# A change to a kernel

A Trainium2 kernel in raw Bass. Each change is traced through the code before it is run; then its result is given, and at the end why.

## The inputs

From the reference program:

~~~python
D_MODEL = 1024
BATCH = 1
SEQ = 512
DEPTH = 1
D_SSM = 512
SSM_GROUP = 16
N_SSM_GROUPS = D_SSM // SSM_GROUP
SSM_STATE = 64
D_ATTN = 512
HEAD_DIM = 64
N_HEADS = D_ATTN // HEAD_DIM
D_MIX = D_SSM + D_ATTN
D_IN = D_SSM + 3 * D_ATTN
MOBA_BLOCK = 256
MOBA_TOPK = 3
Q_CHUNK = 32
N_BUCKETS = 32
MAX_DISTANCE = 128
N_MEM = 256
X_HEADS = 4
X_HEAD_DIM = 128
D_X = X_HEADS * X_HEAD_DIM
D_FF = 2816
CONV_W = 3
EPS = 1e-6
NEG = -1e30
kernel_name = 'hybrid_s5_moba_memxattn_convffn'
~~~

The reference program's inputs, by name, type and shape:

~~~text
x: float32 [1, 512, 1024]
mem: float32 [1, 256, 1024]
norm_mix: float32 [1, 1024]
w_in: float32 [1, 1024, 2048]
attn_qn: float32 [1, 64]
attn_kn: float32 [1, 64]
ssm_lam_re: float32 [1, 32, 64]
ssm_lam_im: float32 [1, 32, 64]
ssm_log_step: float32 [1, 32]
ssm_b_re: float32 [1, 32, 64, 16]
ssm_b_im: float32 [1, 32, 64, 16]
ssm_c_re: float32 [1, 32, 16, 64]
ssm_c_im: float32 [1, 32, 16, 64]
ssm_d: float32 [1, 512]
ssm_w_glu: float32 [1, 512, 512]
ssm_b_glu: float32 [1, 512]
gnorm_ssm: float32 [1, 512]
gnorm_attn: float32 [1, 512]
w_out: float32 [1, 1024, 1024]
rel_bias: float32 [32, 8]
norm_xattn: float32 [1, 1024]
norm_mem: float32 [1, 1024]
x_wq: float32 [1, 1024, 512]
x_wkv: float32 [1, 1024, 1024]
x_wo: float32 [1, 512, 1024]
x_qn: float32 [1, 128]
x_kn: float32 [1, 128]
norm_ffn: float32 [1, 1024]
ffn_w_up: float32 [1, 1024, 5632]
ffn_conv_w: float32 [1, 3, 1, 5632]
ffn_conv_b: float32 [1, 5632]
ffn_w_down: float32 [1, 2816, 1024]
~~~

## The kernel

This version passes the check below. Parts that the changes do not touch are left out, as marked.

~~~python
import math
from contextlib import ExitStack
import numpy as np
import concourse.bass as bass
from concourse import mybir
T = 512
TT = T // 128
D = 1024
KD = D // 128
DS = 512
G, CG, NS = 32, 16, 64
GP = G // 2
H, HD = 8, 64
M = 256
MT = M // 128
XH, XD = 4, 128
DF = 2816
FT = DF // 128
EPS = 1e-6
NEG = -1e30
NB, MAXD = 32, 128
L = 8
NC = T // L
QG = 8
NQ = G // QG
QP = QG // 2
GAINS = [("norm_xattn", 8), ("norm_mem", 8), ("norm_ffn", 8), ("gnorm_ssm", 4),
         ("gnorm_attn", 4), ("ssm_d", 4), ("ssm_b_glu", 4), ("x_qn", 1), ("x_kn", 1),
         ("attn_qn", 1), ("attn_kn", 1)]
N_GAIN = len(GAINS) + 2
COL = {}
_at = 0
for _n, _k in GAINS:
    COL[_n] = _at
    _at += _k
NG = _at
U_SSM, U_Q, U_K, U_V, U_MK, U_MV = 0, 4, 8, 12, 16, 20
# ... lines 38 to 51 stand in the diff
TURN2 = round((2 * math.pi - TURN1) * 2 ** 22) / 2 ** 22
TURN3 = 2 * math.pi - TURN1 - TURN2
TOP = 3.141592
def bucket_table():
    t = np.zeros((NB + 1, 384), np.float32)
    half = NB // 2
    for y in range(384):
        dist = 255 - y
        if dist < 0:
            t[NB, y] = 1.0
            continue
        b = dist
        if dist >= half:
            b = min(half + int(math.log(dist / half) / math.log(MAXD / half) * (NB - half)), NB - 1)
        t[b, y] += 1.0
        t[NB - 1, y] -= 1.0
    return t
def layer(nc, A, out):
    f32, f32r = mybir.dt.float32, mybir.dt.float32r
    ALU, ACT, AX = mybir.AluOpType, mybir.ActivationFunctionType, mybir.AxisListType
    scr_u = nc.dram_tensor("scr_u", (DS, L, NC), f32).ap()
    scr_y = nc.dram_tensor("scr_y", (NQ, 128, QG, NC), f32).ap()
    scr_t = nc.dram_tensor("scr_t", (H * 384,), f32).ap()
    scr_b = nc.dram_tensor("scr_b", (128 * H * 384,), f32).ap()
    ctx = ExitStack()
    with ctx:
        def sb(name, shape, dt=f32):
            return ctx.enter_context(nc.sbuf_tensor(name, shape, dt))
        def sem(name):
            return ctx.enter_context(nc.semaphore(name))
        wring = sb("wring", [128, 4, 2, 1024], f32r)
        xs = sb("xs", [128, 2, KD, T], f32r)
        bs = sb("bs", [128, 2, 2048], f32r)
        raw = sb("raw", [128, 2, 2048])
        ident = sb("ident", [128, 128])
        ones = sb("ones", [128, 1])
# ... lines 88 to 130 left out
        mkrow = region(R0 + 4096, MT, 512)
# ... lines 132 to 137 left out
        uT = region(R1, NQ, T)
        xv = region(R1, MT, 512)
        yT = region(R0 + 5376, NQ, T)
# ... lines 141 to 159 left out
        memr = mrow.rearrange("p (t d) -> p t d", t=MT)
        ccol_flat = ccol[:, :, :].rearrange("p a b -> p (a b)")
        pb = [ctx.enter_context(nc.psum_tensor(f"pb{i}", [128, 512], f32)) for i in range(8)]
# ... lines 163 to 170 left out
        t_in = [sem(f"t_in{q}") for q in range(NQ)]
        sy_out = [sem(f"sy_out{q}") for q in range(NQ)]
        y_in = [sem(f"y_in{q}") for q in range(NQ)]
# ... lines 174 to 194 left out
        w1p_ready, ca_ready = sem("w1p_ready"), sem("ca_ready")
        ab_ready, pw_ready = sem("ab_ready"), sem("pw_ready")
        mem_ready, zz_ready = sem("mem_ready"), sem("zz_ready")
        gelu_ready, glu_in, hb_ready = sem("gelu_ready"), sem("glu_in"), sem("hb_ready")
        y2_ready, ysq_ready, ysum_ready = sem("y2_ready"), sem("ysq_ready"), sem("ysum_ready")
        ym_ready = sem("ym_ready")
        logit_ready, pv_done = sem("logit_ready"), sem("pv_done")
        rl_ready, rlrow_ready, ya_ready = sem("rl_ready"), sem("rlrow_ready"), sem("ya_ready")
        yasq_ready, yasum_ready = sem("yasq_ready"), sem("yasum_ready")
        conv_ready, gate_ready = sem("conv_ready"), sem("gate_ready")
        hff_ready, res_ready = sem("hff_ready"), sem("res_ready")
        XO_BANK, W_BANK = (0, 2, 1, 7), (0, 1, 2, 0, 3, 1, 2, 3)
        uses, fills = {}, [0] * 8
        def use(bank, name):
            uses[name] = (bank, fills[bank])
            fills[bank] += 1
        def plan():
            use(4, "nmix"); use(5, "lam")
            for b in range(4):
                use(b, f"xa{b}")
            for b in range(4):
                use(4 + b, f"xc{b}")
            use(6, "cr"); use(7, "cm"); use(4, "xb"); use(5, "par"); use(6, "relb")
            for m in range(4):
                use(m, f"u{m}")
            def four(pre):
                for i in range(4):
                    use(6 + i % 2, f"{pre}{i}")
            for p in "qkv":
                for t in range(TT):
                    use(t, f"{p}{t}")
            for q in range(NQ):
                use(4, f"w1r{q}"); use(5, f"w1i{q}"); use(6, f"ka{q}"); use(7, f"kb{q}")
                use(4, f"vr{q}"); use(5, f"vi{q}")
                if q > 0:
# ... lines 230 to 238 stand in the diff
            use(0, "mk0"); use(1, "mk1"); use(0, "mv0"); use(1, "mv1")
            use(2, "z0"); use(0, "z1"); use(1, "z2"); use(2, "z3")
            use(5, "kx0"); use(3, "kx1")
            for t in range(TT):
                for half in range(2):
                    use((2 * t + half) % 3, f"g{t}{half}")
            for t in range(TT):
                for half in range(2):
                    use((2 * t + half + 2) % 4, f"o{t}{half}")
                    use(4 + (2 * t + half) % 4, f"x2{t}{half}")
            for t in range(TT):
                use(t % 3, f"qx{t}"); use(min(t, 2), f"qxt{t}")
            for s in range(TT * XH):
                use(3 + s % 3, f"xs{s}"); use(6, f"xp{s}")
            for t in range(TT):
                use(7, f"xpv{t}"); use(XO_BANK[t], f"xo{t}")
                for half in range(2):
                    use(W_BANK[2 * t + half], f"w{t}{half}")
            for t in range(TT):
                for half in range(2):
                    use(4 + (2 * t + half) % 4, f"x3{t}{half}")
            for j in range(2 * FT):
                use(j % 4, f"f{j}")
            for b in range(8):
                use(b, f"d{b}")
        plan()
        DONE = {m: f"u{m}" for m in range(4)}
        DONE.update({U_Q + 3: "q3", U_K + 3: "k3", U_V + 3: "v3", U_MK + 3: "mk1", U_MV + 3: "mv1",
                     U_GLU: "z1", U_GLU + 1: "z3", U_OUT + 2: "g30", U_OUT + 3: "g31",
                     U_OA + 2: "o30", U_OA + 3: "o31", U_XQ + 3: "qx3", U_XO + 1: "w30", U_XO + 3: "w31"})
        DONE.update({U_UP + j: f"f{j}" for j in range(2 * FT)})
        def wait_unit(eng, u, r=0):
            if u in DONE:
                bank, n = uses[DONE[u]]
                eng.wait_ge(bank_full[bank], r + (n + 1))
            else:
                eng.wait_ge(unit_used, r * 4 + sum(v not in DONE for v in range(u + 1)))
        def fill(pe, name, r=0):
            bank, n = uses[name]
            if n > 0:
                pe.wait_ge(bank_free[bank], r + n)
            return pb[bank]
        def filled(ins, name):
            ins.then_inc(bank_full[uses[name][0]], 1)
        def read(eng, name, r=0):
            bank, n = uses[name]
            eng.wait_ge(bank_full[bank], r + (n + 1))
            return pb[bank]
        def drained(ins, name):
            ins.then_inc(bank_free[uses[name][0]], 1)
        def after_drain(eng, name, r=0):
            bank, n = uses[name]
            eng.wait_ge(bank_free[bank], r + (n + 1))
        X_DONE = TT * (H // 2 - 1)
        def pt_evac(eng, copy, s):
            if s >= 4:
                pair = s // 2 - 2
                if pair % 4 == 3:
                    read(eng, f"pv{pair // 4}")
                else:
                    eng.wait_ge(pv_done, pair + 1 - pair // 4)
            n = (s // H + 1) * 128
            p = read(eng, f"pt{s}")
            ins = copy(ptb[:, s % 4, 0:n], p[:, 0:n])
            if s != SS_AT:
                drained(ins, f"pt{s}")
            return p
# ... lines 306 to 373 left out
        def unit_gain(u):
            if U_OA <= u < U_XQ:
                return COL["gnorm_attn"] + 2 * ((u - U_OA) // 2)
# ... lines 377 to 379 left out
        def split_hi(act, u, r=0):
            if u == 0:
                act.wait_ge(first_in, 16)
            else:
                act.wait_ge(raw_in[u // 2 % 2], r * 16 + 16 * (u // 4 + 1))
            if u >= 4:
                wait_unit(act, u - 4, r)
            g = unit_gain(u)
            if g is None:
                ins = nc.scalar.activation(w_unit(u, 0), raw_unit(u), ACT.Copy)
            else:
                for k in range(2):
                    ins = nc.scalar.activation(w_unit(u, 0)[:, k, :], raw_unit(u)[:, k, :], ACT.Copy,
                                               scale=gcol[:, g + k:g + k + 1])
            ins.then_inc(hi_done, 1)
        def split_lo(dve, u, r=0):
            dve.wait_ge(hi_done, r * 4 + (u + 1))
            g = unit_gain(u)
            if g is None:
                ins = nc.vector.tensor_tensor(w_unit(u, 1), raw_unit(u), w_unit(u, 0).bitcast(f32), ALU.subtract)
            else:
                for k in range(2):
                    ins = nc.vector.scalar_tensor_tensor(
                        out=w_unit(u, 1)[:, k, :], in0=raw_unit(u)[:, k, :], scalar=gcol[:, g + k:g + k + 1],
                        in1=w_unit(u, 0)[:, k, :].bitcast(f32), op0=ALU.mult, op1=ALU.subtract)
            ins.then_inc(lo_done, 1)
# ... lines 406 to 414 left out
        EV = [("x", TT, D), ("mem", MT, D), ("q", TT * H, HD), ("k", TT * H, HD), ("mk", MT * XH, XD),
# ... lines 416 to 444 left out
        def _(sync):
# ... lines 446 to 474 left out
            for t in range(MT):
# ... lines 476 to 514 left out
            for q in range(1, NQ):
# ... lines 516 to 519 left out
            sync.wait_ge(su_out, 16 * (NQ - 1))
            u_read(slice(QG, G), u_in)
            sync.wait_ge(tab_out, 16)
            for q in range(NQ - 1):
# ... lines 524 to 528 left out
            after_drain(sync, f"vi{NQ - 1}")
# ... lines 530 to 535 left out
            y_back(NQ - 1)
            load_chunk(sync, 13)
            sync.wait_ge(zz_ready, NQ)
# ... lines 539 to 559 left out
        def _(pool):
# ... lines 561 to 684 left out
            def glu_input(q):
                pool.wait_ge(gelu_ready, q + 1)
                link(nc.gpsimd.tensor_copy(xs[:, 0, 4 + q, :], yT[:, q, :]))
                nc.gpsimd.tensor_tensor(xs[:, 1, 4 + q, :], yT[:, q, :], xs[:, 0, 4 + q, :].bitcast(f32), ALU.subtract)\
                    .then_inc(glu_in, 1)
# ... lines 690 to 693 left out
            pow_event(EVN["mk"])
# ... lines 695 to 722 left out
        def _(act):
# ... lines 724 to 745 left out
            split_hi(act, 0)
# ... lines 747 to 751 left out
            split_hi(act, 1)
# ... lines 753 to 760 left out
            split_hi(act, 2)
            split_hi(act, 3)
# ... lines 763 to 765 left out
            split_hi(act, U_Q)
# ... lines 767 to 775 left out
            act.wait_ge(mem_in, 16 * MT)
            for t in range(MT):
                row_square(act, "mem", t, memr[:, t, :])
            drained(A_(xbc, read(act, "xb")[:, :], ACT.Copy), "xb")
            split_hi(act, U_Q + 1)
# ... lines 781 to 833 left out
            split_hi(act, 6)
            weights_in(0)
            load_chunk(act, 4)
            split_hi(act, 7)
# ... lines 838 to 842 left out
            split_hi(act, 8)
            split_hi(act, 9)
            after_drain(act, "u3")
            rows("q", qk)
            split_hi(act, 10)
            inv_root("q")
            split_hi(act, 11)
# ... lines 850 to 853 left out
            split_hi(act, 12)
# ... lines 855 to 857 left out
            split_hi(act, 13)
# ... lines 859 to 861 left out
            split_hi(act, 14)
# ... lines 863 to 866 left out
            split_hi(act, 15)
            load_chunk(act, 8)
            split_hi(act, 16)
            for i in range(4):
                m_hi(i)
            split_hi(act, 17)
# ... lines 873 to 875 left out
            split_hi(act, 18)
            rows("v", vrow, (0,))
            kernels_in(3)
            for t in range(1, TT):
                rows("v", vrow, (t,))
                kt_evac(t - 1)
            split_hi(act, 19)
            kt_evac(TT - 1)
            load_chunk(act, 10)
            split_hi(act, 20)
            for q in range(3):
                gelu(q)
            split_hi(act, 21)
            def mem_rows(name, dst, t):
                c = EVC["mem"] + t
                drained(A_(dst[:, t, :], read(act, f"{name}{t}")[:, :], ACT.Copy, scale=rs[:, c:c + 1]), f"{name}{t}")
            def tile_hi(name, dst):
                A_(dst, read(act, name)[:, :].rearrange("p (a n) -> p a n", a=4), ACT.Copy).then_inc(act_hi, 1)
            def ya_square(t):
                act.wait_ge(ym_ready, 4)
                after_drain(act, f"pv{t}")
                if t >= 1:
                    act.wait_ge(yasum_ready, t)
                A_(yasq[:, :, :].rearrange("p a n -> p (a n)"), yrow[:, t, :], ACT.Square).then_inc(yasq_ready, 1)
            def ya_hi(t):
                after_drain(act, f"pv{t}")
                A_(xs[:, 0, 4:8, t * 128:(t + 1) * 128], yrow[:, t, :].rearrange("p (a n) -> p a n", a=4), ACT.Copy)\
                    .then_inc(act_hi, 1)
            def factors_in(t):
                drained(A_(yrow[:, t, :], read(act, f"rl{t}")[:, :], ACT.Copy), f"rl{t}")
            def kx_in(i):
                drained(A_(kxT[:, 2 * i:2 * i + 2, :].rearrange("p h m -> p (h m)"), read(act, f"kx{i}")[:, :],
                           ACT.Copy, scale=gcol[:, COL["x_kn"]:COL["x_kn"] + 1]), f"kx{i}")
            def probabilities(s):
                n = (s // H + 1) * 128
                if s >= 4:
                    read(act, f"pt{s - 4}")
                p = read(act, f"sc{s}")
# ... lines 914 to 939 stand in the diff
                if s in YA_AT:
# ... lines 941 to 954 stand in the diff
            ya_square(TT - 1)
            def x_hi(name, t):
                for half in range(2):
                    tile_hi(f"{name}{t}{half}", xs[:, 0, 4 * half:4 * half + 4, t * 128:(t + 1) * 128])
            def h_square(name, last_add, event, i, t):
                after_drain(act, f"{last_add}{t}1")
                row_square(act, event, i, hres[:, t, :])
            for t in range(TT):
                if t == TT - 1:
                    split_hi(act, U_XQ)
                    split_hi(act, U_XQ + 1)
                    split_hi(act, U_XQ + 2)
                h_square("x2", "o", "x2", t, t)
                if t >= 1:
                    x_hi("x2", t - 1)
            split_hi(act, U_XQ + 3)
            x_hi("x2", TT - 1)
            act.wait_ge(x2r_ready, 1)
            def qx_rows(t):
                c = EVC["x2"] + t
                drained(A_(qk[:, t, :], read(act, f"qx{t}")[:, :], ACT.Copy, scale=rs[:, c:c + 1]), f"qx{t}")
            def xo_hi(t):
                tile_hi(f"xo{t}", bs[:, 0, :].rearrange("p (a n) -> p a n", a=4)[:, :, t * 128:(t + 1) * 128])
            qx_rows(0)
            qx_rows(1)
            def x_probabilities(s):
                if s >= 2:
                    read(act, f"xp{s - 2}")
                p = read(act, f"xs{s}")
                act.wait_ge(logit_ready, TT * H + s + 1)
                drained(A_(pbuf[:, s % 2, 0:M], p[:, 0:M], ACT.Exp, bias=nmx[:, 32 + s:33 + s],
                           accum_out=lsum[:, 32 + s:33 + s]), f"xs{s}")
            x_probabilities(0)
            for s in range(TT * XH):
                if s % 2 == 1:
# ... lines 990 to 996 left out
                if s in XO_AT:
                    split_hi(act, U_XO + XO_AT.index(s))
# ... lines 999 to 1003 left out
            split_hi(act, U_UP)
            x_hi("x3", 1)
            h_square("x3", "w", "x32", 0, 2)
            split_hi(act, U_UP + 1)
            split_hi(act, U_UP + 2)
            h_square("x3", "w", "x33", 0, 3)
            split_hi(act, U_UP + 3)
            x_hi("x3", 2)
            x_hi("x3", 3)
            def up_round(i, first=False, split=None):
                for j in range(4):
# ... lines 1015 to 1019 left out
                    split_next(act, split_hi, i, j)
# ... lines 1021 to 1035 left out
            with act.Fori(0, FT // 4 - 1) as r:
                for n in range(4, 8):
                    split_hi(act, U_DOWN + n, r)
                    down_hi(n, r)
            for n in range(FT // 4 * 4, FT):
                split_hi(act, U_DOWN + n)
                down_hi(n)
        @block.vector
        def _(dve):
# ... lines 1045 to 1049 left out
            V = nc.vector
            def tt(o, a, b, op):
                return V.tensor_tensor(o, a, b, op)
            def ts(o, a, s1, s2, o1, o2):
                return V.tensor_scalar(o, a, s1, s2, o1, o2)
            def stt(o, a, s1, b, o1, o2):
                return V.scalar_tensor_tensor(out=o, in0=a, scalar=s1, in1=b, op0=o1, op1=o2)
# ... lines 1057 to 1078 left out
            def head_event(name, src, tiles, heads, pre, last=True):
                for t in tiles:
# ... lines 1081 to 1084 left out
                    else:
                        sqr = qk[:, 3, :] if name == "mk" else sqr_late
                        link(tt(sqr, src[:, t, :], src[:, t, :], ALU.mult))
                    c = EVC[name] + at * heads
                    link(V.reduce_sum(sq[:, c:c + heads], sqr.rearrange("p (h n) -> p h n", h=heads), AX.X))
# ... lines 1090 to 1098 left out
            V.memset(ones[:, :], 1.0).then_inc(ones_ok, 1)
            V.memset(quart[:, :], math.pi / 2)
            dve.wait_ge(ones_ok, 1)
            one = ones[:, 0:1].to_broadcast([128, NC])
            V.tensor_tensor_scan(kidx[:, :], one, one, -1.0, ALU.mult, ALU.add)
            V.memset(relb[NB:NB + 1, :], NEG).then_inc(relb_ok, 1)
            p = read(dve, "nmix")
            drained(V.tensor_copy(nmix[:, :], p[:, 0:KD]), "nmix")
# ... lines 1107 to 1118 left out
            def turn_step():
                link(V.tensor_scalar_mul(c(19), c(7), L / (2 * math.pi)))
                link(V.tensor_scalar_add(c(20), c(19), MAGIC))
                link(stt(c(20), c(20), MAGIC, c(19), ALU.subtract, ALU.subtract))
                link(V.tensor_scalar_add(c(21), c(20), 96.0))
                link(V.tensor_scalar_sub(c(21), c(21), 96.0))
# ... lines 1125 to 1128 left out
            def turns(step):
# ... lines 1130 to 1132 left out
                if step == 1:
                    link(tt(tc, ta, tb, ALU.add))
                    link(V.tensor_scalar_add(tc, tc, MAGIC))
# ... lines 1136 to 1143 left out
            V.tensor_copy(prow[:, 2, :].rearrange("p (b n) -> p b n", b=2),
                          lsrow[:, :].unsqueeze(2).to_broadcast([GP, 2, NS])).then_inc(step_row, 1)
            split_lo(dve, 0)
            p = read(dve, "lam")
            drained(V.tensor_copy(lam[:, :], p[:, 0:3 * GP]), "lam")
            after_drain(dve, "lam")
            V.tensor_scalar_min(c(11), lam[:, 0:GP], -1e-4).then_inc(lre_ready, 1)
            x_half_lo(0, LOW)
            x_half_lo(0, HIGH)
            split_lo(dve, 1)
# ... lines 1154 to 1158 left out
            V.reciprocal(c(12), c(12)).then_inc(den_ready, 1)
            x_half_lo(1, HIGH)
            split_lo(dve, 2)
# ... lines 1162 to 1180 left out
            split_lo(dve, 3)
# ... lines 1182 to 1184 left out
            split_lo(dve, U_Q)
            dve.wait_ge(sq_done, TT + MT)
# ... lines 1187 to 1196 left out
            split_lo(dve, 5)
            u_evac(3)
            turns(2)
            split_lo(dve, 6)
            turns(3)
            split_lo(dve, 7)
            def m_lo(i):
                p = read(dve, f"m{i}")
                dve.wait_ge(act_hi, n_hi[0] + 2)
                for j in range(2):
                    cc = COL["norm_mem"] + 2 * i + j
                    at = slice(i * 512 + j * M, i * 512 + (j + 1) * M)
                    ins = lo_of(p[:, j * M:(j + 1) * M], bs[:, 0, at], bs[:, 1, at], gcol[:, cc:cc + 1])
                drained(ins, f"m{i}")
            def scan(q):
# ... lines 1212 to 1228 left out
                for g in range(QP):
                    decay = sp[:, 6, q * QP + g:q * QP + g + 1].to_broadcast([128, NC])
                    V.tensor_tensor_scan(i1[:, g, :], decay, r1[:, g, :], 0.0, ALU.mult, ALU.add)
                    last = V.tensor_tensor_scan(r0[:, g, :], decay, i0[:, g, :], 0.0, ALU.mult, ALU.add)
# ... lines 1233 to 1249 left out
            split_lo(dve, 8)
            split_lo(dve, 9)
            head_event("q", qk, range(TT), H, "q")
            split_lo(dve, 10)
# ... lines 1254 to 1256 left out
            V.tensor_scalar_mul(hbglu[:, :], gcol[:, b:b + 4], 0.5).then_inc(hb_ready, 1)
            split_lo(dve, 11)
            root("mem", mem_ready)
            scan(1)
            split_lo(dve, 12)
            split_lo(dve, 13)
            skip_in(0)
            head_event("k", qk, (0, 1), H, "k", False)
            split_lo(dve, 14)
# ... lines 1266 to 1269 left out
            split_lo(dve, 15)
            split_lo(dve, 16)
            head_rows("k", qk, range(TT), H, HD)
            skip_in(1)
            split_lo(dve, 17)
            split_lo(dve, 18)
            scan(3)
            V.memset(bias[:, :, 0:256], 0.0).then_inc(far_zero, 1)
            split_lo(dve, 19)
            skip_in(2)
            split_lo(dve, 20)
            dve.wait_ge(far_zero, 1)
            dve.wait_ge(bias_in, 16)
            def normalise(bank, l0, heads, width, t):
                p = read(dve, bank)
                link(V.reciprocal(rl[:, 0:heads], lsum[:, l0:l0 + heads]))
                drained(tt(yrow[:, t, :].rearrange("p (h n) -> p h n", h=heads),
                           p[:, :].rearrange("p (h n) -> p h n", h=heads),
                           rl[:, 0:heads].unsqueeze(2).to_broadcast([128, heads, width]), ALU.mult), bank)
                after_drain(dve, bank)
            def tile_lo(name, hi, lo, last=True):
                ins = lo_of(read(dve, name)[:, :].rearrange("p (a n) -> p a n", a=4), hi, lo)
                drained(ins, name)
            def ya_scale(t):
                p = read(dve, f"pv{t}")
                after_drain(dve, f"rl{t}")
                drained(tt(yrow[:, t, :], p[:, :], yrow[:, t, :], ALU.mult), f"pv{t}")
            def ya_lo(t):
                at = slice(t * 128, (t + 1) * 128)
                lo_of(yrow[:, t, :].rearrange("p (a n) -> p a n", a=4), xs[:, 0, 4:8, at], xs[:, 1, 4:8, at])\
                    .then_inc(ya_ready, 1)
            def inverse_sums(t):
                after_drain(dve, f"sc{H * t + H - 1}")
                V.reciprocal(rl[:, H * t:H * t + H], lsum[:, H * t:H * t + H]).then_inc(rl_ready, 1)
            def residual(name, t, half, factor=1.0):
                o = hres[:, t, half * 512:(half + 1) * 512]
                drained(stt(o, read(dve, name)[:, :], factor, o, ALU.mult, ALU.add), name)
            def g_residual(n):
                residual(f"g{n // 2}{n % 2}", n // 2, n % 2, rs[:, EVC["ss"] + n // 2:EVC["ss"] + n // 2 + 1])
            def logits(s):
                h, n = s % H, (s // H + 1) * 128
                p = read(dve, f"sc{s}")
                V.tensor_tensor_reduce(out=p[:, 0:n], in0=p[:, 0:n], in1=bias[:, h, 512 - n:512], scale=-1.0,
# ... lines 1313 to 1328 stand in the diff
                if s > H and s % H == 2:
                    ya_scale(s // H - 1)
                if s == 5:
                    skip_in(3)
                if s in (MK_ROWS_AT, MK_ROWS_AT + 1):
                    t = s - MK_ROWS_AT
# ... lines 1335 to 1351 stand in the diff
                    if at == s:
                        g_residual(n)
                if s - 1 in SPLIT_AT:
# ... lines 1355 to 1360 stand in the diff
            for n in range(len(G_ADD_AT), 2 * TT):
                g_residual(n)
            ya_lo(TT - 1)
            p = read(dve, "sa")
            drained(V.tensor_copy(ev(sq, "ya"), p[:, 0:TT]), "sa")
            after_drain(dve, "sa")
            mean_sq("ya")
            root("ya")
            def x_lo(name, t):
                for half in range(2):
                    at = (slice(4 * half, 4 * half + 4), slice(t * 128, (t + 1) * 128))
                    tile_lo(f"{name}{t}{half}", xs[:, 0, at[0], at[1]], xs[:, 1, at[0], at[1]])
            for half in range(2):
                for t in range(TT):
                    after_drain(dve, f"g{t}{half}")
            for t in range(TT):
                for half in range(2):
                    c = EVC["ya"] + t
                    if t == TT - 1 and half == 0:
                        split_lo(dve, U_XQ)
                    residual(f"o{t}{half}", t, half, rs[:, c:c + 1])
                if t == TT - 1:
                    split_lo(dve, U_XQ + 1)
                    split_lo(dve, U_XQ + 2)
                if t >= 1:
                    x_lo("x2", t - 1)
            dve.wait_ge(sq_done, TT + MT + TT)
            mean_sq("x2")
            split_lo(dve, U_XQ + 3)
            root("x2", x2r_ready)
            x_lo("x2", TT - 1)
            def qx_event(t):
                head_event(f"qx{t}", qk, [t], XH, "qx")
            def qx_rows(t):
                head_rows(f"qx{t}", qk, [t], XH, XD)
# ... lines 1396 to 1403 left out
            def x3_mean(t):
                dve.wait_ge(sq_done, 2 * TT + MT + t + 1)
# ... lines 1406 to 1417 left out
            def row_max(s):
                p = read(dve, f"xs{s}")
                V.tensor_reduce(nmx[:, 32 + s:33 + s], p[:, 0:M], AX.X, ALU.max, negate=True)\
                    .then_inc(logit_ready, 1)
            row_max(0)
            for s in range(TT * XH):
# ... lines 1424 to 1428 left out
                if s >= 2 and s % 2 == 0:
                    xp_evac(dve, V.tensor_copy, s - 1)
# ... lines 1431 to 1438 left out
                if s - 1 in XO_AT:
                    split_lo(dve, U_XO + XO_AT.index(s - 1))
# ... lines 1441 to 1444 left out
            xp_evac(dve, V.tensor_copy, TT * XH - 1)
# ... lines 1446 to 1453 left out
            split_lo(dve, U_UP)
            x_lo("x3", 1)
            x3_mean(2)
            split_lo(dve, U_UP + 1)
            w_residual(3)
            x3_rows(2)
            split_lo(dve, U_UP + 2)
            x3_mean(3)
            split_lo(dve, U_UP + 3)
# ... lines 1463 to 1466 left out
            def up_round(i):
                for j in range(4):
# ... lines 1469 to 1475 left out
                    split_next(dve, split_lo, i, j)
# ... lines 1477 to 1492 left out
            with dve.Fori(0, FT // 4 - 1) as r:
                for n in range(4, 8):
                    split_lo(dve, U_DOWN + n, r)
                    down_lo(n, r)
            for n in range(FT // 4 * 4, FT):
                split_lo(dve, U_DOWN + n)
# ... lines 1499 to 1504 left out
        def _(pe):
# ... lines 1506 to 1509 left out
            def used(ins, u):
                if u in DONE:
                    filled(ins, DONE[u])
                else:
                    ins.then_inc(unit_used, 1)
            def cols_unit(u, kts, xhi, bank_names, halfway=None):
                pe.wait_ge(lo_done, u + 1)
                wh, wl = w_unit(u, 0), w_unit(u, 1)
                for i, name in enumerate(bank_names):
# ... lines 1519 to 1524 left out
                    filled(last, name)
            def rows_tile(u, u0, units, act_tile, t, tiles, name):
# ... lines 1527 to 1529 left out
                p = fill(pe, name) if j == 0 else pb[uses[name][0]]
# ... lines 1531 to 1534 left out
                if j == units - 1:
                    filled(last, name)
# ... lines 1537 to 1546 left out
            def mk_tile(n):
                rows_tile(U_MK + n // MT, U_MK, 4, m_tile, n % MT, MT, f"mk{n % MT}")
            def mv_tile(n):
                rows_tile(U_MV + n // MT, U_MV, 4, m_tile, n % MT, MT, f"mv{n % MT}")
            pe.wait_ge(ident_ok, 1)
            def x_transposes(t):
                pe.wait_ge(x_in[t], 16)
                half, name = t // 2, f"x{'ac'[t // 2]}"
                for d in range(KD):
                    p = pb[4 * half + d // 2]
# ... lines 1557 to 1560 left out
                    if t % 2 == 1 and d % 2 == 1:
                        filled(last, f"{name}{d // 2}")
            def u_half(u, half):
# ... lines 1564 to 1566 left out
                at, p = slice(half * 256, half * 256 + 256), pb[uses[f"u{u}"][0]]
# ... lines 1568 to 1572 left out
                if half == 1:
                    filled(last, f"u{u}")
            pe.wait_ge(nrow_in, 16)
            p = fill(pe, "nmix")
            filled(tr(p[:, 0:KD], nrow[:, :]), "nmix")
            for i in range(12):
                mm(pb[7][:, 0:128], ident[:, :], ident[:, :])
# ... lines 1580 to 1585 left out
            filled(last, "lam")
# ... lines 1587 to 1593 left out
            def token_factors(name, event):
                p = fill(pe, name)
                for t in range(TT):
                    cc = EVC[event] + t
                    last = mm(p[:, t * 128:(t + 1) * 128], rs[:, cc:cc + 1].to_broadcast([128, 128]), ident[:, :])
                filled(last, name)
            u_unit(2)
            pe.wait_ge(c_in, 16 * 4)
            for i, name in enumerate(("cr", "cm")):
# ... lines 1603 to 1605 left out
                filled(last, name)
# ... lines 1607 to 1615 left out
            filled(tr(p[:, 152:240], crow[:, 1, :]), "par")
# ... lines 1617 to 1619 left out
            filled(mm(p[0:H, 0:384], relb[:, :], qk[0:NB + 1, 3, 0:384]), "relb")
            def m_transposes(i):
                if i == 0:
                    pe.wait_ge(mem_in, 16 * MT)
# ... lines 1624 to 1627 left out
                filled(last, f"m{i}")
            def weights_in(q):
                pe.wait_ge(w1p_ready, q + 1)
                for i, n in enumerate("ri"):
# ... lines 1632 to 1634 left out
                    filled(last, f"w1{n}{q}")
            def kernels_in(q):
                pe.wait_ge(ca_ready, q + 1)
                p = [fill(pe, f"k{n}{q}") for n in "ab"]
                for a in range(QP):
                    at = slice(a * (L + 1) * CG, a * (L + 1) * CG + L * CG)
                    for part in range(2):
                        for b in range(2):
# ... lines 1643 to 1645 left out
                            if a == QP - 1 and part == 1:
                                filled(last, f"k{'ab'[b]}{q}")
            def states_in(q):
# ... lines 1649 to 1651 left out
                for i, n in enumerate("ri"):
# ... lines 1653 to 1658 left out
                    filled(last, f"v{n}{q}")
            def outputs(q, a):
# ... lines 1661 to 1666 left out
                p = [pb[uses[f"y{n}{q}"][0]] for n in "eo"]
# ... lines 1668 to 1671 left out
                for part in range(2):
                    for b in range(2):
# ... lines 1674 to 1676 left out
                        if a == QP - 1 and part == 1:
                            filled(last, f"y{'eo'[b]}{q}")
            def head_transposes(pre, base, src, t):
# ... lines 1680 to 1683 left out
                filled(last, f"{pre}{t}")
# ... lines 1685 to 1730 left out
            def scores(s):
                t, j = s // H, s % H // 2
                p = [fill(pe, f"sc{s + b}") for b in range(2)]
                for a in range(t + 1):
                    for b in range(2):
# ... lines 1736 to 1738 left out
                        if a == t:
                            filled(last, f"sc{s + b}")
            def prob_transposes(pre, sc, s, tiles, ring, last_of_fill=True):
                after_drain(pe, f"{sc}{s}")
                p = fill(pe, f"{pre}{s}")
                for a in range(tiles):
                    last = tr(p[:, a * 128:(a + 1) * 128], pbuf[:, s % ring, a * 128:(a + 1) * 128])
                if last_of_fill:
                    filled(last, f"{pre}{s}")
            def values(s):
                t, j = s // H, s % H // 2
                after_drain(pe, f"pt{s}")
                after_drain(pe, f"pt{s + 1}")
                p = fill(pe, f"pv{t}") if j == 0 else pb[uses[f"pv{t}"][0]]
                for a in range(t + 1):
                    for b in range(2):
                        at = (s % H + b) * HD
                        last = mm(p[b * HD:(b + 1) * HD, j * 128:(j + 1) * 128], vrow[:, a, at:at + HD],
                                  ptb[:, (s + b) % 4, a * 128:(a + 1) * 128], a == 0, a == t)
                if j == H // 2 - 1:
                    filled(last, f"pv{t}")
                else:
                    last.then_inc(pv_done, 1)
            def factors(t):
                pe.wait_ge(rlrow_ready, t + 1)
                p = fill(pe, f"rl{t}")
                for j in range(4):
                    last = tr(p[:, j * 128:(j + 1) * 128], yrow[:, t, j * 128:(j + 1) * 128])
                filled(last, f"rl{t}")
            def x_values(s):
                t, h = s // XH, s % XH
                after_drain(pe, f"xp{s}")
                p = fill(pe, f"xpv{t}") if h == 0 else pb[uses[f"xpv{t}"][0]]
                for a in range(MT):
                    last = mm(p[:, h * XD:(h + 1) * XD], ptb[:, s % 2, a * 128:(a + 1) * 128],
                              xv[:, a, h * XD:(h + 1) * XD], a == 0, a == MT - 1)
                if h == XH - 1:
                    filled(last, f"xpv{t}")
                else:
                    last.then_inc(pv_done, 1)
            NMK = 2 * TT + MT
            def glu_half(m, half):
                u, at = U_GLU + m // 2, slice(m % 2 * 128, m % 2 * 128 + 128)
                pe.wait_ge(lo_done, u + 1)
                p = pb[uses[f"z{m}"][0]] if half else fill(pe, f"z{m}")
                for k in (2 * half, 2 * half + 1):
                    last = mm3(p[:, :], w_unit(u, 0)[:, k, at], w_unit(u, 1)[:, k, at], xs[:, 0, 4 + k, :],
                               xs[:, 1, 4 + k, :], k == 0, k == 3)
                if half == 1:
                    filled(last, f"z{m}")
            def piece(t, u, j, half, units, act_tile, name):
                if t == 0:
                    pe.wait_ge(lo_done, u + 1)
                p = fill(pe, name(t, half)) if j == 0 else pb[uses[name(t, half)][0]]
                for k in range(2):
                    kk = 2 * j + k
                    last = mm3(p[:, :], act_tile(0, kk, t), act_tile(1, kk, t), w_unit(u, 0)[:, k, :],
                               w_unit(u, 1)[:, k, :], kk == 0, kk == 2 * units - 1)
                if j == units - 1:
                    filled(last, name(t, half))
                elif t == TT - 1:
                    last.then_inc(unit_used, 1)
            def sout_piece(t, i):
                if t == 0:
                    pe.wait_ge(ym_ready, 4 if i >= 2 else 2)
                piece(t, U_OUT + i, i // 2, i % 2, 2, x_tile, lambda t, half: f"g{t}{half}")
            def tile_transposes(name, src):
                p = fill(pe, name)
                for a in range(4):
                    last = tr(p[:, a * 128:(a + 1) * 128], src[:, a * 128:(a + 1) * 128])
                filled(last, name)
            def kx_transposes(i):
                pe.wait_ge(xn_ready, NMK)
                p = fill(pe, f"kx{i}")
                for h in range(2):
                    for t in range(MT):
                        last = tr(p[:, h * M + t * 128:h * M + (t + 1) * 128],
                                  mkrow[:, t, (2 * i + h) * XD:(2 * i + h + 1) * XD])
                filled(last, f"kx{i}")
            for t in range(TT):
                after_drain(pe, f"qt{t}")
                after_drain(pe, f"kt{t}")
            scores(0)
            for a in range(QP):
                outputs(3, a)
# ... lines 1824 to 1854 stand in the diff
            factors(TT - 1)
            def out_piece(t, i):
                piece(t, U_OA + i, i // 2, i % 2, 2, lambda part, k, t: x_tile(part, 4 + k, t), lambda t, half: f"o{t}{half}")
            def xq_piece(t, i):
                piece(t, U_XQ + i, i, 0, 4, x_tile, lambda t, half: f"qx{t}")
            def xo_piece(t, i):
                piece(t, U_XO + i, i % 2, i // 2, 2, o_tile, lambda t, half: f"w{t}{half}")
            def h_transposes(name, t, src):
                for half in range(2):
                    tile_transposes(f"{name}{t}{half}", src[:, half * 512:(half + 1) * 512])
            def x2_transposes(t):
                after_drain(pe, f"o{t}0")
                after_drain(pe, f"o{t}1")
                h_transposes("x2", t, hres[:, t, :])
            for t in range(TT):
                if t == 1:
                    pe.wait_ge(yasum_ready, TT)
                    p = fill(pe, "sa")
                    for i in range(TT):
                        last = mm(p[:, i:i + 1], yasum[:, i, :], ones[:, 0:1])
                    filled(last, "sa")
                pe.wait_ge(ya_ready, t + 1)
                for i in range(4):
                    out_piece(t, i)
                if t >= 1:
                    x2_transposes(t - 1)
            def x2_ready(t):
                after_drain(pe, f"x2{t}0")
                after_drain(pe, f"x2{t}1")
            for t in range(2):
                x2_ready(t)
                for i in range(4):
                    xq_piece(t, i)
                if t == 0:
                    x2_transposes(TT - 1)
            def qx_transposes(t):
                pe.wait_ge(xn_ready, NMK + t + 1)
                tile_transposes(f"qxt{t}", qk[:, t, :])
            def x_scores(s):
# ... lines 1894 to 1897 left out
                filled(mm(p[:, 0:M], qT[:, h, t * 128:(t + 1) * 128], kxT[:, h, :]), f"xs{s}")
# ... lines 1899 to 1914 left out
            for s in range(TT * XH):
# ... lines 1916 to 1927 left out
                prob_transposes("xp", "xs", s, MT, 2)
# ... lines 1929 to 1944 left out
            def up_half(k, half):
# ... lines 1946 to 1949 left out
                p = pb[uses[f"f{k}"][0]]
# ... lines 1951 to 1953 left out
                if half == 1:
                    filled(last, f"f{k}")
# ... lines 1956 to 1963 left out
            with pe.Fori(1, FT // 2) as i:
                for j in range(4):
# ... lines 1966 to 1970 left out
                    filled(last, f"f{j}")
            def down_unit(n, r=0):
# ... lines 1973 to 1975 left out
                for b in range(8):
                    t, half = b // 2, b % 2
                    p = fill(pe, f"d{b}") if n == 0 else pb[b]
# ... lines 1979 to 1989 left out
            for b in range(8):
                t, half = b // 2, b % 2
                cols = slice(half * 512, (half + 1) * 512)
                for n in range(FT - 3, FT):
# ... lines 1994 to 1998 left out
                    last = mm3(pb[b][:, :], bs[:, 0, at], bs[:, 1, at], w_unit(u, 0)[:, 0, cols], w_unit(u, 1)[:, 0, cols],
                               False, n == FT - 1)
                filled(last, f"d{b}")
# ... lines 2002 to 2020 left out
~~~

## The check

Each version is built for the chip and then run in the instruction-level simulator with its race detector on. The run must end, and the outputs must be finite and agree with the reference within bounds. A version can fail by a data race, a semaphore race, a deadlock, NaN or inf, wrong values, a read of memory that it has not written, or a refusal by the build. The simulator fills memory that was never written with NaN and refuses most reads of bytes that still belong to an earlier tile. The race detector takes semaphore waits and drains, with what follows from them, as order. Queue order serves between TensorE's matmuls and transposes, except in the row-tile case below; on another engine it does not order a compute instruction's write after an earlier compute instruction's read, whatever the distance. It also counts as data races, when nothing orders them, two engines on one PSUM bank and 32-partition quadrant, reads included; two matmuls from different row tiles of one tiling mode into one bank and quadrant; and two Pool instructions in which different Q7 cores both read or both write the same 16 partitions, the cores being counted from each operand's start partition. A wait on an engine's compute instruction covers its earlier compute instructions. Most reads of SBUF or PSUM bytes last written under another tensor's name are refused, padding included.

## Change 1, to the kernel above

~~~diff
--- before.py
+++ after.py
@@ -38,14 +38,13 @@
 U_GLU, U_OUT, U_XQ, U_XO, U_UP, U_DOWN = 24, 26, 34, 38, 42, 86
 U_OA = U_OUT + 4
 U_END = U_DOWN + FT
-MV_AT = [0, 1, 2, 3, 4, 5, 6, 7]
 GLU_AT = [8, 10, 12, 14]
-SS_AT, MK_ROWS_AT = 20, 2
-SOUT_AT = [(16, 0, 0), (17, 0, 1), (18, 1, 0), (20, 0, 2), (21, 0, 3), (22, 1, 2), (24, 1, 1), (25, 1, 3), (26, 2, 0),
-           (26, 2, 2), (27, 2, 1), (28, 2, 3), (28, 3, 0), (29, 3, 1), (30, 3, 2), (31, 3, 3)]
-G_ADD_AT = [23, 23, 24, 26, 27, 29, 31]
+SS_AT, MK_ROWS_AT = 19, 2
+SOUT_AT = [(16, 0, 0), (16, 0, 1), (18, 1, 0), (20, 0, 2), (20, 0, 3), (22, 1, 2), (22, 1, 1), (24, 1, 3), (24, 2, 0),
+           (26, 2, 2), (26, 2, 1), (28, 2, 3), (28, 3, 0), (30, 3, 1), (30, 3, 2), (30, 3, 3)]
+G_ADD_AT = [21, 21, 23, 25, 27, 29]
 XO_AT = [4, 5, 6, 8]
-SPLIT_AT = {0: 22, 1: 23, 2: 24, 4: 25, 8: 26, 9: 27, 13: 28, 16: 29, 29: 30, 30: 31, 31: 32}
+SPLIT_AT = {0: 22, 1: 23, 2: 24, 4: 25, 8: 26, 9: 27, 13: 28, 16: 29, 29: 30, 31: 31}
 YA_AT = [20, 22, 27]
 MAGIC = 12582912.0
 TURN1 = 6.28125
@@ -230,9 +229,9 @@
                     four(("qt", "m", "kt")[q - 1])
                 use(6, f"ye{q}"); use(7, f"yo{q}")
             for s in range(TT * H):
-                use(3 + s % 3, f"sc{s}"); use(6, f"pt{s}")
                 if s >= H and s % H == 0:
                     use(6, f"rl{s // H - 1}")
+                use(3 + s % 3, f"sc{s}"); use(6, f"pt{s}")
             for t in range(TT):
                 use(7, f"pv{t}")
             use(6, "rl3"); use(6, "sa")
@@ -914,26 +913,26 @@
                 act.wait_ge(logit_ready, s + 1)
                 drained(A_(pbuf[:, s % 4, 0:n], p[:, 0:n], ACT.Exp, scale=-1.0, bias=nmx[:, s:s + 1],
                            accum_out=lsum[:, s:s + 1]), f"sc{s}")
+            act.wait_ge(mem_ready, 1)
+            mem_rows("mk", mkrow, 0)
             probabilities(0)
             y_out(3)
-            act.wait_ge(mem_ready, 1)
-            for t in range(MT):
-                mem_rows("mk", mkrow, t)
+            mem_rows("mk", mkrow, 1)
             for s in range(TT * H):
-                if s % 2 == 1 and s - 1 != SS_AT:
+                if s % 2 == 1:
                     pt_evac(act, lambda o, i: A_(o, i, ACT.Copy), s - 1)
                 if s + 1 < TT * H:
                     probabilities(s + 1)
-                if s > H and s % H == 1:
+                if s >= H and s % H == 0:
                     factors_in(s // H - 1)
                 if s in SPLIT_AT:
                     split_hi(act, SPLIT_AT[s])
                 if s == 5:
                     gelu(3)
-                if s - 2 in MV_AT[6:]:
-                    mem_rows("mv", xv, s - 2 - MV_AT[6])
-                if s - 2 in GLU_AT:
-                    m = GLU_AT.index(s - 2)
+                if s in (7, 8):
+                    mem_rows("mv", xv, s - 7)
+                if s - 1 in GLU_AT:
+                    m = GLU_AT.index(s - 1)
                     if m == 0:
                         act.wait_ge(hb_ready, 1)
                     drained(A_(sg[:, m, :], read(act, f"z{m}")[:, :], ACT.Tanh, scale=0.5, bias=hbglu[:, m:m + 1]), f"z{m}")
@@ -941,14 +940,15 @@
                     ya_square(YA_AT.index(s))
                 if s - 1 in YA_AT:
                     ya_hi(YA_AT.index(s - 1))
-                if s - 4 in GLU_AT:
-                    c = GLU_AT.index(s - 4)
+                if s - 3 in GLU_AT:
+                    c = GLU_AT.index(s - 3)
                     act.wait_ge(y2_ready, c + 1)
                     g = COL["gnorm_ssm"] + c
                     A_(xs[:, 0, c, :], yT[:, c, :], ACT.Copy, scale=gcol[:, g:g + 1]).then_inc(act_hi, 1)
                     A_(sg[:, c, :], yT[:, c, :], ACT.Square).then_inc(ysq_ready, 1)
             kx_in(0)
             kx_in(1)
+            split_hi(act, U_OA + 2)
             factors_in(TT - 1)
             split_hi(act, U_OA + 3)
             ya_hi(TT - 1)
@@ -1313,16 +1313,17 @@
                                        scalar=3.0e38, op0=ALU.add, op1=ALU.min,
                                        accum_out=nmx[:, s:s + 1]).then_inc(logit_ready, 1)
             logits(0)
+            logits(1)
             split_lo(dve, 21)
             for s in range(TT * H):
-                if s + 1 < TT * H:
+                if s % 2 == 1 and s + 1 < TT * H:
                     logits(s + 1)
+                    logits(s + 2)
                 if s >= H and s % H == 0:
                     inverse_sums(s // H - 1)
                 if s >= 2 and s % 2 == 0:
-                    pt_evac(dve, V.tensor_copy, s - 1)
+                    p = pt_evac(dve, V.tensor_copy, s - 1)
                 if s == SS_AT + 1:
-                    p = pt_evac(dve, V.tensor_copy, SS_AT)
                     drained(V.tensor_copy(ev(sq, "ss"), p[:, 384:384 + TT]), f"pt{SS_AT}")
                     after_drain(dve, f"pt{SS_AT}")
                     mean_sq("ss")
@@ -1335,17 +1336,17 @@
                     head_event("mk", mkrow, [t], XH, "mk", t == MT - 1)
                 if s == MK_ROWS_AT + 3:
                     head_rows("mk", mkrow, range(MT), XH, XD)
-                if s - 5 in GLU_AT:
-                    cc = GLU_AT.index(s - 5)
+                if s - 4 in GLU_AT:
+                    cc = GLU_AT.index(s - 4)
                     g = gcol[:, COL["gnorm_ssm"] + cc:COL["gnorm_ssm"] + cc + 1]
                     lo_of(yT[:, cc, :], xs[:, 0, cc, :], xs[:, 1, cc, :], g).then_inc(ym_ready, 1)
                 if s - 1 in YA_AT:
                     ya_lo(YA_AT.index(s - 1))
-                if s - 3 in GLU_AT:
-                    m = GLU_AT.index(s - 3)
+                if s - 2 in GLU_AT:
+                    m = GLU_AT.index(s - 2)
                     after_drain(dve, f"z{m}")
                     stt(yT[:, m, :], sg[:, m, :], 1.0, yT[:, m, :], ALU.add, ALU.mult).then_inc(y2_ready, 1)
-                if s == SS_AT + 3:
+                if s == SS_AT + 2:
                     root("ss")
                     dve.wait_ge(h_in, 16 * TT)
                 for n, at in enumerate(G_ADD_AT):
@@ -1355,6 +1356,7 @@
                     split_lo(dve, SPLIT_AT[s - 1])
             inverse_sums(TT - 1)
             pt_evac(dve, V.tensor_copy, TT * H - 1)
+            split_lo(dve, U_OA + 1)
             split_lo(dve, U_OA + 2)
             ya_scale(TT - 1)
             split_lo(dve, U_OA + 3)
@@ -1824,31 +1826,32 @@
                 mk_tile(4 + a)
             for t in range(TT):
                 after_drain(pe, f"v{t}")
-            for s in range(TT * H):
-                if s in MV_AT:
-                    mv_tile(MV_AT.index(s))
-                for half in range(2):
-                    if s - half in GLU_AT:
-                        if s == GLU_AT[0]:
-                            pe.wait_ge(glu_in, NQ)
-                        glu_half(GLU_AT.index(s - half), half)
+            for s in range(0, TT * H, 2):
+                if s < H:
+                    mv_tile(s)
+                    mv_tile(s + 1)
+                if s in GLU_AT:
+                    for half in range(2):
+                        pe.wait_ge(glu_in, 2 + 2 * half)
+                        glu_half(GLU_AT.index(s), half)
                 for at, t, i in SOUT_AT:
                     if at == s:
                         sout_piece(t, i)
-                if s % 2 == 0 and s + 2 < TT * H:
+                if s >= H and s % H == 0:
+                    factors(s // H - 1)
+                if s + 2 < TT * H:
                     scores(s + 2)
-                if s > H and s % H == 1:
-                    factors(s // H - 1)
-                if s % 2 == 1 and s >= 3:
-                    values(s - 3)
-                prob_transposes("pt", "sc", s, s // H + 1, 4, s != SS_AT)
-                if s == SS_AT:
+                prob_transposes("pt", "sc", s, s // H + 1, 4)
+                if s >= 2:
+                    values(s - 2)
+                prob_transposes("pt", "sc", s + 1, s // H + 1, 4, s + 1 != SS_AT)
+                if s + 1 == SS_AT:
                     pe.wait_ge(ones_ok, 1)
                     pe.wait_ge(ysum_ready, 1)
-                    p = pb[uses[f"pt{s}"][0]]
+                    p = pb[uses[f"pt{SS_AT}"][0]]
                     for t in range(TT):
                         last = mm(p[:, 384 + t:385 + t], sg[:, 0, t * 128:(t + 1) * 128], ones[:, 0:1])
-                    filled(last, f"pt{s}")
+                    filled(last, f"pt{SS_AT}")
             kx_transposes(0)
             kx_transposes(1)
             values(TT * H - 2)
~~~

### Trace

1. Hunks in order.
- Constants: MV_AT is removed. SS_AT goes 20→19. SOUT_AT and G_ADD_AT move; G_ADD_AT has 6 entries. Unit 31 splits at 31 and unit 32 leaves the table.
- Plan: `rl` now precedes `pt{s}` on bank 6.
- ACT: `mk0` is evacuated before `probabilities(0)`. Factors, mv, tanh and xs writes come one trip earlier. `split_hi(U_OA + 2)` follows the loop.
- DVE: logits go in pairs at odd s. The ss copy follows `pt_evac(19)`. ym and y2 shift by one, root ss is at 21, and `split_lo(U_OA + 1)` follows the loop.
- PE: the loop steps by 2, with values(s-2) between two transposes.

2. Does bank 6 keep its fill order? At s=8 the plan gives pt7, rl0, pt8. PE block 6 ends with pt7, and block 8 runs factors(0), scores(10), pt8, values(6), pt9. At the tail pt31, rl3, sa match `factors(TT - 1)` after the loop. The order agrees.

3. Do the score banks circle? Block s fills sc{s+2} and sc{s+3}. For s=0, sc2 takes bank 5 and sc3 takes bank 3, which needs sc0 drained by `probabilities(0)`; that needs logits(0), which precedes the DVE loop. For s=16, sc18 (bank 3) needs sc15 drained and sc19 (bank 4) needs sc16, exponentiated at ACT trip 15 after logits(16) at DVE trip 15, from scores(16) in block 14. For s=30 no scores are issued; logits(30) and (31) run at DVE trip 29. DVE trip 31 issues none. No cycle.

4. Transposes in block s: pt{s} needs pt{s-1}, evacuated at DVE trip s. pt{s+1} needs pt{s}, evacuated at ACT trip s+1 before `probabilities(s+2)`. `pt_evac(s)` needs values(s-4), issued in block s-2. For s=12, pair 4 waits pv_done >= 4, met by pairs 0, 1, 2 and 4 (values(8), block 10). For s=10, pair 3 reads pv0, filled by values(6) in block 8. pbuf reuse keeps `read(act, f"pt{s - 4}")`.

5. Factors at s=8: `inverse_sums(0)` at DVE trip 8 waits sc7, drained at ACT trip 6. Then comes rlrow. The rl0 fill needs pt7, drained later in the same DVE trip. PE waits with nothing needed from block 8. `factors_in(0)` at ACT trip 8 follows probabilities(9), whose logits came at DVE trip 7. `ya_scale(0)` at DVE trip 10 has pv0 from block 8. values(8) in block 10 needs pv0 drained, which trip 10 does after pt_evac(9). It closes; trips 16 and 24 repeat it.

6. mv and glu banks. Blocks 0, 2, 4, 6 take mv tiles 0-1, 2-3, 4-5, 6-7 on units 20, 21, 22, 23. The low parts come before the loop for 20 and 21, and at DVE trips 1 and 2 for 22 and 23. mv0 (bank 0) needs mk0 drained and mv1 (bank 1) needs mk1, both before the ACT loop. mv0 and mv1 are drained at ACT trips 7 and 8. xv shares R1 with uT: skip_in(3) is at DVE trip 5, and `gelu(3)` on ACT trip 5 consumes its result, before trip 7. The wait in gelu is unprinted, but its order before the mv write is unchanged.

7. z0 is filled in block 8. `glu_in >= 2` covers k=0,1 and 4 covers k=2,3, as one Pool stream increments in order. Tanh falls at ACT 9, 11, 13, 15; y2 at DVE 10, 12, 14, 16; xs hi at ACT 11, 13, 15, 17; ym at DVE 12, 14, 16, 18. act_hi and lo_of keep one sequence, c 0..3 then ya at 21, 23, 28. The y2 write of yT[0] follows z0, which needed glu_in 4, so the Pool reads are over. z3 on bank 2 in block 14 has z0 drained at trip 9.

8. Sum-of-squares. ysum needs ACT trip 17, which needs nothing from TensorE after block 16. A single `filled` follows the small matmuls. DVE trip 20 runs `pt_evac(19)` without draining, then the drained copy. ACT evacuates even s only. root("ss") at 21 stands before the adds at 21. Pool order is unprinted; the producers (ysq at 17, mean at 20, ya_square at 20 and 22) all remain reachable, since logits(23) precedes root at trip 21.

9. SOUT banks (2t+half)%3. Block 16: g00, g01 on banks 0, 1, freed by z1 and z2 at ACT 11 and 13. Block 18: g10 on bank 2, freed by z3. Block 20 ends g00 and g01, added at DVE 21. Block 22: g10 ends (added 23) and g11 starts on bank 0. Block 24: g11 ends (25) and g20 starts on bank 1. Block 26: g20 ends (27), g21 starts on bank 2 after g10. Block 28: g21 ends (29), g30 starts on bank 0 after g11. Block 30: g31 on bank 1 after g20, then both end. Every j=0 precedes j=1. ym 2 is ready by DVE 14 and ym 4 by DVE 18. The adds after the loop are n=6,7.

10. Weight slots. split_hi(24) at ACT 2 waits unit 20, used in block 0; 25 at 4 waits 21 (block 2); 26 at 8 waits 22 (block 4); 27 at 9 waits mv1 (block 6); 28 at 13 waits z1 (block 10); 29 at 16 waits z3 (block 14); 30 at 29 waits the (28,3,0) piece; 31 at 31 waits (30,3,1); 32 waits g30 and 33 waits g31, both block 30. Low order 30 (trip 30), 31, 32, 33 after the loop matches hi_done. kx_in before split_hi(32) needs only the PE tail, before values(30); pt31 is evacuated ahead of the DVE splits.

11. The moved `mem_rows("mk", mkrow, 0)`. mk0 completes at mk_tile(6), after outputs(3,2) if the tiles alternate as `mk_tile(4 + a)` suggests. Does ACT waiting there block outputs(3)? Its inputs precede this point and scores(0) is already issued, so no. Formerly y_out(3) put all output matmuls before the mkrow write. Now outputs(3,3) may still be reading when `region(R0 + 4096, MT, 512)` is written. The neighbouring regions and the outputs operands are left out; no printed line shows an overlap. DVE's mk event runs at trips 2 and 3, after both drains.

12. No printed cycle, bank clash or stale slot was found. The riskiest new access is the early mkrow write; its source is closed by `read(act, "mk0")`, while its WAR against the last outputs rests on unprinted placement. A data race there is the residual fault. The forecast is a pass.

Verdict before the run: it passes the check (chance of passing: 74 in 100).

### Result

The version passed the check. It also gave the right result on a Trainium2 chip.

## Why change 1 passed

A near version deadlocked:

~~~text
DeadlockException: Deadlock detected!
simulate(): machine quiescent with 33 timeline(s) still parked — deadlock:
  core 0 I-1154: parked on SemWait { wait: SyncWait { sync_type: semaphore, id: 161, ant_name: Some("bank_free3"), wait_mode: sem_ge_imm, wait_value: Some(18), wait_reg: None }, receive_overhead_ns: 4 }
  core 0 I-2232: parked on SemWait { wait: SyncWait { sync_type: semaphore, id: 156, ant_name: Some("bank_full6"), wait_mode: sem_ge_imm, wait_value: Some(54), wait_reg: None }, receive_overhead_ns: 7 }
[cut]
~~~

From that version to this one:

~~~diff
--- before.py
+++ after.py
@@ -1357,4 +1357,5 @@
             inverse_sums(TT - 1)
             pt_evac(dve, V.tensor_copy, TT * H - 1)
+            split_lo(dve, U_OA + 1)
             split_lo(dve, U_OA + 2)
             ya_scale(TT - 1)
~~~

The easiest place to break is the low part of weight unit 31 (`U_OA + 1`, as `U_OA` = 30). Its entry in `SPLIT_AT` moves from key 30 to key 31. ACT tests `if s in SPLIT_AT` and still meets 31 at its last trip. VectorE tests `if s - 1 in SPLIT_AT` and would need trip 32, which does not exist. The added `split_lo(dve, U_OA + 1)` supplies that half, before units 32 and 33.

Without it VectorE raises `lo_done` for units 0 to 30, 32 and 33, which makes 33. `out_piece(0, 3)` uses unit 33 and waits for `lo_done` 34. The next increment, `split_lo(dve, U_XQ)`, stands behind `read(dve, "sa")`, while TensorE fills "sa" only at t == 1, after that piece.

The message fits. By the plan "sa" is fill 53 of bank 6, so its read waits for `bank_full6` 54, as I-2232 does. "o01" is fill 17 of bank 3, so `h_square`'s `after_drain` waits for 18, as I-1154 does, likely on ACT. TensorE's own park lies in the cut part, so its place is likely. The rule comes from the code: `lo_done` is a plain count, and a skipped unit leaves every later wait one short.

The trace in hindsight. Step 10 decided it: "Low order 30 (trip 30), 31, 32, 33 after the loop" is exactly what the near version broke. It checked the order, but did not spell out that key 31 falls outside the VectorE loop, nor the count of 34 that `out_piece(0, 3)` needs.

The recounted banks, trips and `pv_done` values agree with the code.

Step 11 rested on left-out region placement; the tile order it hedged is printed, since `mk_tile(4 + a)` directly follows `outputs(3, a)` in one loop. The pass settles for the simulator that the early `mkrow` write makes no reported race. Step 8 left the Pool order open, and step 6 the wait in `gelu`; the pass closes both there. The chip run separately showed the right result.

To carry over. When a split table read at `s` by one engine and at `s - 1` by another gets a key equal to the last trip, check that the lagging engine makes that call after the loop, and count its semaphore up to the first wait that needs it.
